# A change to a kernel

A Trainium2 kernel in raw Bass. Each change is traced through the code before it is run; then its result is given, and at the end why.

## The inputs

From the reference program:

~~~python
D_MODEL = 1024
BATCH = 1
SEQ = 1024
DEPTH = 2
CHUNK = 64
N_MIXERS = 2
N_SB_LAYERS = (DEPTH + 1) // 2
N_CV_LAYERS = DEPTH // 2
SB_HEADS = 16
SB_HEAD_DIM = D_MODEL // SB_HEADS
Q_BLOCK = 128
CONV_WIDTH = 31
N_EXPERTS = 16
N_GROUPS = 4
EXPERTS_PER_GROUP = N_EXPERTS // N_GROUPS
TOP_K = 2
D_EXPERT = 512
EXPERT_BLOCK = 256
NORM_EPS = 1e-6
kernel_name = "hybrid_stickbreak_conformer_groupmoe"
_drawn_inputs = setup_inputs
def setup_inputs(seed: int = 0) -> dict:
    key = jax.random.key(seed)
    ks = jax.random.split(key, 24)
    D, F, E = D_MODEL, D_EXPERT, N_EXPERTS
    nrm = lambda k, shape, s: jax.random.normal(k, shape, jnp.float32) * s
    return {
        "x": nrm(ks[0], (BATCH, SEQ, D), 1.0),
        "c": nrm(ks[1], (BATCH, D), 1.0),
        "norm1_g": 1.0 + nrm(ks[2], (DEPTH, D), 0.02),
        "norm2_g": 1.0 + nrm(ks[3], (DEPTH, D), 0.02),
        "w_ada": nrm(ks[4], (DEPTH, D, 6 * D), 0.5 * D ** -0.5),
        "b_ada": nrm(ks[5], (DEPTH, 6 * D), 0.02),
        "sb_w_qkv": nrm(ks[6], (N_SB_LAYERS, D, 3 * D), D ** -0.5),
        "sb_w_o": nrm(ks[7], (N_SB_LAYERS, D, D), D ** -0.5),
        "cv_w_in": nrm(ks[8], (N_CV_LAYERS, D, 2 * D), D ** -0.5),
        "cv_b_in": nrm(ks[9], (N_CV_LAYERS, 2 * D), 0.02),
        "cv_w_dw": nrm(ks[10], (N_CV_LAYERS, CONV_WIDTH, D), CONV_WIDTH ** -0.5),
        "cv_b_dw": nrm(ks[11], (N_CV_LAYERS, D), 0.02),
        "cv_ln_g": 1.0 + nrm(ks[12], (N_CV_LAYERS, D), 0.02),
        "cv_ln_b": nrm(ks[13], (N_CV_LAYERS, D), 0.02),
        "cv_w_out": nrm(ks[14], (N_CV_LAYERS, D, D), D ** -0.5),
        "cv_b_out": nrm(ks[15], (N_CV_LAYERS, D), 0.02),
        "w_router": nrm(ks[16], (D, E), D ** -0.5),
        "b_router": nrm(ks[17], (E,), 0.01),
        "moe_w_gate": nrm(ks[18], (DEPTH, E, D, F), D ** -0.5),
        "moe_w_up": nrm(ks[19], (DEPTH, E, D, F), D ** -0.5),
        "moe_w_down": nrm(ks[20], (DEPTH, E, F, D), F ** -0.5),
        "final_g": 1.0 + nrm(ks[21], (D,), 0.02),
    }
def setup_inputs(seed=0):
    import zlib
    import numpy as np
    out = dict(_drawn_inputs(seed))
    spreads = {}
    factors = {'cv_b_in': 4.233,
     'cv_b_dw': 3.283,
     'cv_ln_g': 3.633,
     'cv_ln_b': 4.353,
     'cv_b_out': 3.555,
     'final_g': 2.75}
    for name, (base, spread) in spreads.items():
        noise = np.random.default_rng([zlib.crc32(name.encode()), seed]).standard_normal(out[name].shape)
        drawn = base * np.exp(spread * noise) if base else spread * noise
        out[name] = __import__('jax').numpy.asarray(drawn.astype(out[name].dtype))
    for name, factor in factors.items():
        out[name] = (out[name] * factor).astype(out[name].dtype)
    return out
~~~

## The kernel

This version passes the check below. Parts that the changes do not touch are left out, as marked.

~~~python
from contextlib import ExitStack
import concourse.bass as bass
from concourse import mybir
P = 128
T, D, F, E = 1024, 1024, 512, 16
HEADS, HD = 16, 64
TT, DC = T // P, D // P
GROUPS, EPG = 4, 4
CW = 31
EPS = 1e-6
PIECE = DC * 512
# ... lines 12 to 20 stand in the diff
PE_CHUNKS = (5, 6, 7)
TURNED = [(0, c) for c in range(DC)] + [(1, c) for c in (0, 1, 5, 6, 7, 2, 3, 4)]
VECTOR_CHUNKS = 2 * DC - len(PE_CHUNKS)
# ... lines 24 to 26 left out
def trunk(nc, x, c_col, b_ada, final_g, vec_cols, b_out, b_router, w_router, w_ada, w_qkv, w_o, w_in, w_out,
          w_gate_up, w_down, out):
    f32, i32 = mybir.dt.float32, mybir.dt.int32
    ALU, ACT, AX = mybir.AluOpType, mybir.ActivationFunctionType, mybir.AxisListType
    ds = bass.ds
    mod_dram = nc.dram_tensor("mod_rows", (2 * 6 * D,), f32, kind="Internal").ap()
    h_dram = [nc.dram_tensor(f"h_rows{l}", (T, D), f32, kind="Internal").ap() for l in range(2)]
    y_dram = [nc.dram_tensor(f"expert_rows{l}", (MAXBLK * UNIT, D), f32, kind="Internal").ap() for l in range(2)]
    ctx = ExitStack()
    with ctx:
        def sb(name, shape, dt=f32):
            return ctx.enter_context(nc.sbuf_tensor(name, shape, dt))
        def sem(name):
            return ctx.enter_context(nc.semaphore(name))
        xq = sb("xq", [P, TT, DC, P])
        kv = sb("kv", [P, 4 * PIECE])
        hT = sb("hT", [P, DC, T])
        ring = sb("ring", [P, 3, PIECE])
        bcA, bcB, bcC = sb("bcA", [P, D]), sb("bcB", [P, D]), sb("bcC", [P, D])
        pbuf = sb("pbuf", [P, 2, D + 2])
# ... lines 47 to 53 stand in the diff
        modc = sb("modc", [P, 4, 2, DC])
        cond = sb("cond", [P, DC])
        wr = sb("wr", [P, DC, 32])
        brt = sb("brt", [P, E])
        ss, rstd = sb("ss", [P, TT]), sb("rstd", [P, TT])
        tokid, tile_first = sb("tokid", [P, TT]), sb("tile_first", [P, TT])
# ... lines 60 to 70 stand in the diff
        b_in_c, w_dw_c = cols[:, 8:24], cols[:, 24:24 + 248].rearrange("p (c k) -> p c k", c=DC)
        b_dw_c, ln_g_c, ln_b_c = cols[:, 272:280], cols[:, 280:288], cols[:, 288:296]
        norm_c = cols[:, 296:296 + 4 * DC]
        hbuf = [pbuf[:, 0, 0:D], pbuf[:, 1, 0:D], bcA[:, :], bcB[:, :]]
        def hrow(n, t):
            return kv[:, D * t:D * (t + 1)] if n == 1 else hbuf[t % 4]
        vslot = [kv[:, (2 + u) * PIECE:(3 + u) * PIECE] for u in range(2)]
        bias = oT[:, :, :].rearrange("p c t -> p (c t)").rearrange("p (u n) -> p u n", u=2)
# ... lines 79 to 90 left out
        b_gated = kv[:, o_:o_ + D]
        o_ += FIRST * D
        usig = kv[:, o_:o_ + 2 * WIDTH[0]].rearrange("p (b t) -> p b t", b=2)
        cv_pe = kv[:, o_:o_ + len(PE_CHUNKS) * WIDTH[1]].rearrange("p (b t) -> p b t", t=WIDTH[1])
        o_ += 2 * WIDTH[0]
        cv = kv[:, o_:o_ + 2 * WIDTH[0]].rearrange("p (b t) -> p b t", b=2)
# ... lines 97 to 106 stand in the diff
        hots = hflat[:, 4608:8192].bitcast(mybir.dt.bfloat16)
        low_hot = hots[:, 0:2 * TT * P].rearrange("p (n q) -> p n q", q=P)
        high_hot, high_row, high_tile = (
            hots[:, 2 * TT * (P + k * TABLE):2 * TT * (P + (k + 1) * TABLE)].rearrange("p (n b) -> p n b", b=TABLE)
            for k in range(3))
        def tmp(n, w=E):
            return spare[:, n * P:n * P + TT * w].rearrange("p (t e) -> p t e", t=TT)
# ... lines 114 to 120 stand in the diff
        ada_first = [sem(f"ada_first{n}") for n in range(FIRST_ADA)]
        ada_loaded = [sem(f"ada_loaded{u}") for u in range(2)]
        bias_loaded = [sem(f"bias_loaded{u}") for u in range(2)]
        row_stored = [sem(f"row_stored{u}") for u in range(2)]
        ada_used, ada_row, row_turned = sem("ada_used"), sem("ada_row"), sem("row_turned")
        bias_zeroed, ada_step, ada_summed, ada_reduced, row_kept = (
            sem("bias_zeroed"), sem("ada_step"), sem("ada_summed"), sem("ada_reduced"), sem("row_kept"))
        bc_loaded, gate_loaded, modc_loaded, modc_made = (sem("bc_loaded"), sem("gate_loaded"), sem("modc_loaded"),
                                                          sem("modc_made"))
        root_done = sem("root_done")
        sq_done, h_made, h_turned, h_kept, h_kept2 = (sem("sq_done"), sem("h_made"), sem("h_turned"), sem("h_kept"),
                                                      sem("h_kept2"))
        h_stored = [sem(f"h_stored{b}") for b in range(4)]
# ... lines 134 to 138 left out
        oT_kept, wo_done, wo_scaled, x_again, x_made = (sem("oT_kept"), sem("wo_done"), sem("wo_scaled"),
                                                        sem("x_again"), sem("x_made"))
        cv_loaded = [sem(f"cv_loaded{k}") for k in range(3)]
        values_done, gates_done, usig_done, u_done, conv_done = (
            sem("values_done"), sem("gates_done"), sem("usig_done"), sem("u_done"), sem("conv_done"))
        conv_turned, conv_kept, diag_made, taps_summed, taps_kept = (
            sem("conv_turned"), sem("conv_kept"), sem("diag_made"), sem("taps_summed"), sem("taps_kept"))
        act_step, ln_root, ln_scaled, bn_made, normed, turned_back, ln_done = (
            sem("act_step"), sem("ln_root"), sem("ln_scaled"), sem("bn_made"), sem("normed"), sem("turned_back"),
            sem("ln_done"))
        out_done, out_kept, out_read, out_used = sem("out_done"), sem("out_kept"), sem("out_read"), sem("out_used")
        both = lambda name: [sem(f"{name}{l}") for l in range(2)]
        scT_made = both("scT_made")
# ... lines 152 to 159 stand in the diff
            both("up_done"), both("silu_done"), both("ha_made"), both("ha_turned"), both("haT_kept"))
# ... lines 161 to 167 stand in the diff
        MOD = [(0, 0, 1, 2), (0, 3, 4, 5), (1, 0, 1, 2), (1, 3, 4, 5)]
        def qk_bank(n):
# ... lines 170 to 208 left out
        def _(sp):
# ... lines 210 to 224 left out
            for j in range(8):
                if j < 3:
                    sp.wait_ge(ada_used, (2, 3, 4)[j])
                else:
                    sp.wait_ge(proj_done, (4, 8, 12, 16, 32)[j - 3])
                sp.dma_start(ring[:, j % 3, :], w_qkv[j] if j < 6 else w_o[j - 6]).then_inc(at_loaded[j % 3], 16)
                if j == 2:
                    for u in range(2):
                        sp.dma_start(vslot[u], w_ada[FIRST_ADA + u]).then_inc(ada_loaded[u], 16)
                if 2 <= j <= 4:
                    with sp.Fori(*((1, 4), (4, 7), (7, REST_ADA // 2))[j - 2]) as i:
                        for u in range(2):
                            sp.wait_ge(ada_summed, 2 * i + u - 1)
                            sp.dma_start(vslot[u], w_ada[ds(2 * i + u + FIRST_ADA, 1)].rearrange("a p n -> (a p) n")
                                         ).then_inc(ada_loaded[u], 16)
            for l in range(2):
# ... lines 241 to 259 stand in the diff
            first_expert(0, 0, 2)
            sp.wait_ge(wo_done, 2 * TT)
            for k in range(2):
                first_expert(0, 0, k)
            sp.wait_ge(h_turned, 2 * TT)
            for b in range(4):
                sp.wait_ge(h_stored[b], 16 * TT // 4)
# ... lines 267 to 269 left out
            for j in range(10):
                if j >= 3:
                    sp.wait_ge(gates_done if j % 2 else values_done, 2 * (j - 1) if j % 2 else 2 * (j - 2))
# ... lines 273 to 280 left out
            sp.wait_ge(out_used, FIRST)
            first_expert(1, 1, 2)
            experts(1)
            for t in range(TT):
                sp.wait_ge(final_made, t + 1)
                sp.dma_start(out[t * P:(t + 1) * P, :], pbuf[:, t % 2, 0:D]).then_inc(out_stored[t % 2], 16)
            for b in range(2):
                sp.wait_ge(out_stored[b], 16 * TT // 2)
        @block.gpsimd
        def _(pool):
            nc.gpsimd.memset(ident[:, :], 0.0)
            nc.gpsimd.memset(upper[:, :], 1.0)
# ... lines 293 to 299 stand in the diff
            nc.gpsimd.affine_select(out=ident[:, :], in_=ident[:, :], compare_op=ALU.not_equal, fill=1.0, base=0,
# ... lines 301 to 308 stand in the diff
                                    pattern=[[1, P]], channel_multiplier=-1).then_inc(const_made, 1)
            for n, (pattern, base, mul, width) in enumerate((([[P, TT]], 0, 1, TT), ([[0, TT], [-1, GROUPS]], GROUPS, 0,
                                                              TT * GROUPS), ([[0, TT], [-1, E]], E, 0, TT * E))):
                if n:
                    pool.wait_ge(dve_step, n)
                nc.gpsimd.iota(iota_i[:, 0:width], pattern=pattern, base=base, channel_multiplier=mul).then_inc(
                    const_made, 1)
            def load_modc(n):
                l, shift, scale, gate = MOD[n]
                with nc.allow_non_contiguous_dma("a vector by its chunks, to columns"):
                    pool.dma_start(modc[:, n, 0, :], mod_col(l, shift)).then_inc(modc_loaded, 16)
# ... lines 320 to 330 stand in the diff
            pool.wait_ge(bias_zeroed, 1)
            for n in range(REST_ADA + 2):
# ... lines 333 to 348 left out
            for qb in range(TT):
                if qb:
                    pool.wait_ge(sq_done, TT + qb)
                pool.dma_start(bcB[:, :], x[qb * P:(qb + 1) * P, :]).then_inc(x_again, 16)
# ... lines 353 to 393 stand in the diff
                    for k in range(2):
                        pool.indirect_dma_start(
                            out=ygat[t % 4][:, k, :], out_offset=None, in_=y_dram[l],
                            in_offset=bass.IndirectOffsetOnAxis(ap=dest[:, k, t:t + 1], axis=0)
                        ).then_inc(y_gathered[l][t % 4], 16)
            for t in range(TT - 1):
                store_h(1, t)
# ... lines 401 to 414 stand in the diff
            act.wait_ge(cols_loaded, 64)
            nc.scalar.activation(cond[:, :], ccol, ACT.Silu).then_inc(cond_made, 1)
# ... lines 417 to 421 left out
            def roots(n, t, tiles=1):
                nc.scalar.activation(rstd[:, t:t + tiles], ss[:, t:t + tiles], ACT.Sqrt, bias=eps[:, :],
                                     scale=1.0 / D).then_inc(root_done, tiles)
            def norm_keep(n, t):
                act.wait_ge(h_turned, TT * n + t + 1)
                for c in range(4):
                    ins = nc.scalar.activation(hT[:, c, t * P:(t + 1) * P],
                                               bank(turn_bank(n, t))[:, c * P:(c + 1) * P], ACT.Identity,
                                               bias=modc[:, n, 0, c:c + 1], scale=modc[:, n, 1, c:c + 1])
# ... lines 431 to 449 left out
            for cc in range(16):
# ... lines 451 to 454 left out
                src = bank(qk_bank(cc), 2)
# ... lines 456 to 467 left out
            def omegas(p, u):
# ... lines 469 to 472 left out
                nc.scalar.activation(omega[:, u, 0:w], z_of(p, u)[:, 0:w], ACT.Sigmoid,
                                     scale=-HD ** -0.5).then_inc(omega_done, 1)
            def betas(p, u):
# ... lines 476 to 478 left out
                nc.scalar.activation(beta[:, u, 0:w], z_of(p, u)[:, 0:w], ACT.Sigmoid,
                                     scale=HD ** -0.5).then_inc(sig_done, 1)
# ... lines 481 to 516 left out
            roots(1, 0, TT - 1)
            def moe(l):
# ... lines 519 to 538 stand in the diff
            act.wait_ge(modc_made, 4)
            for t in range(TT):
# ... lines 541 to 544 left out
            def gate(i):
# ... lines 546 to 549 left out
                nc.scalar.activation(in_parts(h, usig[:, i % 2, 0:WIDTH[h]]), parts(h, gates_bank(i)), ACT.Sigmoid,
                                     bias=b_in_c[:, 8 + c:9 + c]).then_inc(usig_done, 1)
# ... lines 552 to 571 left out
            def keep_taps(c):
# ... lines 573 to 575 left out
                nc.scalar.activation(cv_pe[:, n, :], bank(2 + n % 2)[:, 0:WIDTH[1]], ACT.Identity,
                                     bias=b_dw_c[:, c:c + 1]).then_inc(taps_kept, 1)
# ... lines 578 to 582 left out
            def normalise(g):
                h = g // FIRST
                row = xt[h][:, g - FIRST * h, :]
                nc.scalar.activation(row, row, ACT.Identity, scale=ln_rstd[:, g:g + 1],
                                     bias=ln_shift[:, g:g + 1]).then_inc(normed, 1)
# ... lines 588 to 687 left out
        def _(dve):
            steps = [0]
            def step(ins):
                steps[0] += 1
                ins.then_inc(dve_step, 1)
                dve.wait_ge(dve_step, steps[0])
# ... lines 694 to 793 left out
            def moe(l):
# ... lines 795 to 841 left out
                dest_f, slot_f = dest[:, :, :].rearrange("p k t -> p (k t)"), spare[:, 18 * P:18 * P + 4 * TT].rearrange(
                    "p (h n) -> p h n", h=2)
                nb, cum, zero = (spare[:, (14 + n) * P:(14 + n) * P + E] for n in range(3))
                step(V.memset(zero, 0.0))
# ... lines 846 to 857 stand in the diff
                                     nb.unsqueeze(1).to_broadcast([P, TT, E]), ALU.add))
                for k, m in enumerate((m0, m1)):
                    step(V.tensor_tensor(a, b, m, ALU.mult))
                    step(V.tensor_reduce(one(11)[:, :, 0], a, AX.X, ALU.add))
                    step(V.tensor_copy(dest[:, k, :], one(11)[:, :, 0]))
                step(V.tensor_single_scalar(slot_i[:, 0, :], dest_f, UNIT - 1, ALU.bitwise_and))
                step(V.tensor_single_scalar(slot_i[:, 1, :], dest_f, UNIT.bit_length() - 1, ALU.arith_shift_right))
                step(V.tensor_copy(slot_f, slot_i[:, :, :]))
                V.tensor_tensor(low_hot, lane[:, :].unsqueeze(1).to_broadcast([P, 2 * TT, P]),
                                slot_f[:, 0, :].unsqueeze(2).to_broadcast([P, 2 * TT, P]), ALU.is_equal)
                step(V.tensor_tensor(high_hot, lane[:, 0:TABLE].unsqueeze(1).to_broadcast([P, 2 * TT, TABLE]),
                                     slot_f[:, 1, :].unsqueeze(2).to_broadcast([P, 2 * TT, TABLE]), ALU.is_equal))
                V.tensor_scalar(high_row, high_hot, tokid[:, 0:1], None, ALU.mult).then_inc(hot_made[l], 1)
                for k in range(2):
                    V.tensor_tensor(high_tile[:, TT * k:TT * (k + 1), :], high_hot[:, TT * k:TT * (k + 1), :],
# ... lines 873 to 879 stand in the diff
                    step(V.tensor_reduce(wts[:, k, :], a, AX.X, ALU.add))
                step(V.tensor_tensor(one(11)[:, :, 0], wts[:, 0, :], wts[:, 1, :], ALU.add))
                step(V.reciprocal(one(11)[:, :, 0], one(11)[:, :, 0]))
                for k in range(2):
# ... lines 884 to 912 stand in the diff
                                            ALU.add))
                V.scalar_tensor_tensor(xtile(t), ygat[t % 4][:, 1, :], wts[:, 1, t:t + 1], xtile(t), ALU.mult,
                                       ALU.add).then_inc(x_added[l], 1)
# ... lines 916 to 919 left out
            dve.wait_ge(const_made, 6)
            V.tensor_copy(lane[:, :], iota_i[:, :])
            moe(0)
            for t in range(TT + 2):
                if t < TT:
                    combine(0, t)
                if 1 <= t <= TT:
                    norm_scale(2, t - 1)
# ... lines 928 to 934 stand in the diff
                ins = V.tensor_tensor(xtile(t), xtile(t), b_gated, ALU.add)
            step(ins)
            def gated(i):
# ... lines 938 to 940 left out
                at = CW - 1 + WIDTH[0] * h
                V.scalar_tensor_tensor(in_parts(h, u_all[:, c, at:at + WIDTH[h]]), parts(h, values_bank(i)),
                                       b_in_c[:, c:c + 1], in_parts(h, usig[:, i % 2, 0:WIDTH[h]]), ALU.add,
                                       ALU.mult).then_inc(u_done, 1)
# ... lines 945 to 1028 left out
        def _(pe):
# ... lines 1030 to 1173 left out
            def moe(l):
# ... lines 1175 to 1181 left out
                mm(bank(5)[:, 0:P], ones[:, :], run[:, 0:P], start=False, stop=True)
                mm(bank(5)[:, P:P + E], ones[:, :], run[:, P:P + E], start=True, stop=True).then_inc(counted[l], 1)
                pe.wait_ge(hot_made[l], 3)
                for n in range(2 * TT):
                    mm(bank(6)[:, 0:TABLE], low_hot[:, n, :], high_row[:, n, :], start=(n == 0), stop=False)
# ... lines 1187 to 1238 stand in the diff
            for t in range(TT - 2, TT):
                turn(1, t)
# ... lines 1241 to 1245 left out
            def gated_input(i, part):
# ... lines 1247 to 1251 left out
                for b in range(2 - h):
                    at = WIDTH[0] * h + w * b
# ... lines 1254 to 1258 left out
            def turn_chunk(n):
                h, c = TURNED[n]
                if h and c in PE_CHUNKS:
                    pe.wait_ge(taps_kept, c - PE_CHUNKS[0] + 1)
                    src = cv_pe[:, c - PE_CHUNKS[0], :]
                else:
                    pe.wait_ge(conv_done, DC * h + c + 1)
                    src = cv[:, (DC * h + c) % 2, :]
# ... lines 1267 to 1271 left out
            def sum_taps(c, taps):
# ... lines 1273 to 1278 left out
                for k in taps:
                    at = WIDTH[0] + k
# ... lines 1281 to 1390 left out
    def gate_up(gate, up):
        halves = [v.reshape(-1, DC, P, 2, 2, P) for v in (gate, up)]
        w = np.stack(halves, axis=5).transpose(0, 3, 2, 1, 4, 5, 6)
        return np.ascontiguousarray(w).reshape(-1, P, DC * 512)
# ... lines 1395 to 1424 left out
~~~

## The check

Each version is built for the chip and then run in the instruction-level simulator with its race detector on. The run must end, and the outputs must be finite and agree with the reference within bounds. A version can fail by a data race, a semaphore race, a deadlock, NaN or inf, wrong values, a read of memory that it has not written, or a refusal by the build. The simulator fills memory that was never written with NaN and refuses most reads of bytes that still belong to an earlier tile. The race detector takes semaphore waits and drains, with what follows from them, as order. Queue order serves between TensorE's matmuls and transposes, except in the row-tile case below; on another engine it does not order a compute instruction's write after an earlier compute instruction's read, whatever the distance. It also counts as data races, when nothing orders them, two engines on one PSUM bank and 32-partition quadrant, reads included; two matmuls from different row tiles of one tiling mode into one bank and quadrant; and two Pool instructions in which different Q7 cores both read or both write the same 16 partitions, the cores being counted from each operand's start partition. A wait on an engine's compute instruction covers its earlier compute instructions. Most reads of SBUF or PSUM bytes last written under another tensor's name are refused, padding included.

## Change 1, to the kernel above

~~~diff
--- before.py
+++ after.py
@@ -12,9 +12,12 @@
 ADA = 12
 FIRST_ADA = 4
 REST_ADA = 2 * ADA - FIRST_ADA
-UNIT = 64
-MAXBLK = (2 * T + E * (UNIT - 1)) // UNIT + 1
-TABLE = MAXBLK + 2
+UNIT = 32
+QUARTERS = P // UNIT
+MINBLK = 2
+MAXBLK = 2 * T // UNIT + MINBLK * (E - 2)
+TABLE = MAXBLK + 4
+QUARTER = D // QUARTERS
 FIRST = 5
 TILES = (FIRST, TT - FIRST)
 WIDTH = (P * FIRST, T - P * FIRST)
@@ -47,7 +50,7 @@
         oT = sb("oT", [P, DC, P])
         ident, ones, upper = sb("ident", [P, P]), sb("ones", [P, P]), sb("upper", [P, P])
         identb, maskb = sb("identb", [P, P], mybir.dt.bfloat16), sb("maskb", [P, P], mybir.dt.bfloat16)
-        eps = sb("eps", [P, 1])
+        eps, table_ahead = sb("eps", [P, 1]), sb("table_ahead", [P, 2])
         lane = sb("lane", [P, P])
         iota_i = sb("iota_i", [P, P], i32)
         cols = sb("cols", [P, 296 + 4 * DC])
@@ -60,11 +63,11 @@
         pref_e, pref_g = sb("pref_e", [P, TT, E]), sb("pref_g", [P, TT, GROUPS])
         dest = sb("dest", [P, 2, TT], i32)
         wts = sb("wts", [P, 2, TT])
-        bounds = sb("bounds", [1, E + 1], i32)
+        bounds = sb("bounds", [1, E + 2], i32)
         slot_i = sb("slot_i", [P, 2, 2 * TT], i32)
         slot_tok = sb("slot_tok", [P, TABLE], i32)
-        idx_now = sb("idx_now", [P, 1], i32)
-        high_half = sb("high_half", [P, 1])
+        idx_now = sb("idx_now", [P, 2], i32)
+        quarter_of = sb("quarter_of", [P, 1])
         ln_sum, ln_mean, ln_var, ln_rstd, ln_shift = (sb(f"ln_{k}", [P, TT]) for k in ("sum", "mean", "var", "rstd", "shift"))
         bn_part, bn_all = sb("bn_part", [P, 2, 6]), sb("bn_all", [P, TILES[1], 2])
         ccol = cols[:, 0:8]
@@ -97,10 +100,11 @@
         y_new = kv[:, o_:o_ + D]
         scT = oT[:, 0:2, :]
         hflat = hT[:, :, :].rearrange("p c t -> p (c t)")
-        xg, xT = hflat[:, 0:512], hflat[:, 512:1024].rearrange("p (c t) -> p c t", c=DC)
-        sg, ha = hflat[:, 1024:1280], hflat[:, 1280:1536]
-        haT = hflat[:, 1536:1792].rearrange("p (f j t) -> p f j t", f=2, j=2)
-        yo = hflat[:, 1792:2304]
+        xg = [hflat[:, QUARTER * u:QUARTER * (u + 1)] for u in range(2)]
+        xs = hflat[:, 768:768 + QUARTER]
+        xT = hflat[:, 512:768].rearrange("p (c t) -> p c t", c=DC)
+        sg, ha, haT = hflat[:, 1024:1152], hflat[:, 1152:1280], hflat[:, 1280:1408]
+        yo_all = hflat[:, 1792:1792 + 2 * QUARTER]
         wset = [[ring[:, k, :] for k in range(3)], [kv[:, k * PIECE:(k + 1) * PIECE] for k in range(3)]]
         spare = kv[:, 3 * PIECE:4 * PIECE]
         ygat = [kv[:, 2 * D * b:2 * D * (b + 1)].rearrange("p (k d) -> p k d", k=2) for b in range(4)]
@@ -114,7 +118,7 @@
         ps = ctx.enter_context(nc.psum_tensor("ps", [P, 8 * 512], f32))
         def bank(b, n=1):
             return ps[:, 512 * b:512 * (b + n)]
-        const_made = sem("const_made")
+        const_made, quarters_made = sem("const_made"), sem("quarters_made")
         x_loaded, cols_loaded = [sem(f"x_loaded{h}") for h in range(2)], sem("cols_loaded")
         cond_made = sem("cond_made")
         zeros_made = sem("zeros_made")
@@ -152,8 +156,8 @@
         logits_done, score_done, picked, counted, hot_made = (
             both("logits_done"), both("score_done"), both("picked"), both("counted"), both("hot_made"))
         bounds_made, table_summed, table_made = both("bounds_made"), both("table_summed"), both("table_made")
-        w_loaded = [[[sem(f"w_loaded{l}{s}{k}") for k in range(3)] for s in range(2)] for l in range(2)]
-        warmed = sem("warmed")
+        w_loaded = [[sem(f"w_loaded{s}{k}") for k in range(3)] for s in range(2)]
+        warmed, idx_made, x_ready = sem("warmed"), both("idx_made"), both("x_ready")
         x_gathered, x_turned, x_turned2, xT_kept, xT_kept2 = (
             both("x_gathered"), both("x_turned"), both("x_turned2"), both("xT_kept"), both("xT_kept2"))
         up_done, silu_done, ha_made, ha_turned, haT_kept = (
@@ -161,7 +165,7 @@
         down_done, y_kept = both("down_done"), both("y_kept")
         stored = both("stored")
         y_gathered = [[sem(f"y_gathered{l}{b}") for b in range(4)] for l in range(2)]
-        x_added = both("x_added")
+        x_added, rows_stored, y_stored = both("x_added"), both("rows_stored"), both("y_stored")
         dve_step = sem("dve_step")
         final_made, out_stored = sem("final_made"), [sem(f"out_stored{b}") for b in range(2)]
         block = ctx.enter_context(nc.Block())
@@ -241,19 +245,19 @@
                 sp.wait_ge(stored[l], 16)
             def first_expert(l, s, k):
                 src = w_down[l * E + s] if k == 2 else w_gate_up[2 * (l * E + s) + k]
-                sp.dma_start(wset[s][k], src).then_inc(w_loaded[l][s][k], 16)
+                sp.dma_start(wset[s][k], src).then_inc(w_loaded[s][k], 16)
             def experts(l):
                 sp.wait_ge(bounds_made[l], 1)
                 with sp.Fori(1, E // 2) as i:
                     for s in range(2):
                         ends = sp.value_load(bounds[0:1, ds(2 * i + s - 1, 1)], min_val=1, max_val=MAXBLK)
-                        sp.wait_ge(up_done[l], 2 * ends)
+                        sp.wait_ge(up_done[l], ends)
                         for k in range(2):
                             sp.dma_start(wset[s][k], w_gate_up[ds(4 * i + 2 * s + 2 * l * E + k, 1)].rearrange(
-                                "a p n -> (a p) n")).then_inc(w_loaded[l][s][k], 16)
+                                "a p n -> (a p) n")).then_inc(w_loaded[s][k], 16)
                         sp.wait_ge(down_done[l], ends)
                         sp.dma_start(wset[s][2], w_down[ds(2 * i + s + l * E, 1)].rearrange("a p n -> (a p) n")
-                                     ).then_inc(w_loaded[l][s][2], 16)
+                                     ).then_inc(w_loaded[s][2], 16)
                 ends = sp.value_load(bounds[0:1, E - 1:E], min_val=1, max_val=MAXBLK)
                 sp.wait_ge(down_done[l], ends)
             sp.wait_ge(av_done, PAIRS)
@@ -293,7 +297,7 @@
             nc.gpsimd.memset(ones[:, :], 1.0)
             nc.gpsimd.memset(maskb[:, :], 0.0)
             nc.gpsimd.memset(eps[:, :], EPS)
-            nc.gpsimd.memset(high_half[:, :], 1.0)
+            nc.gpsimd.memset(quarter_of[:, :], 3.0)
             nc.gpsimd.memset(identb[:, :], 0.0)
             nc.gpsimd.memset(pbuf[:, :, D:D + 2], 1.0).then_inc(const_made, 1)
             pool.wait_ge(const_made, 1)
@@ -301,8 +305,11 @@
                                     pattern=[[-1, P]], channel_multiplier=1)
             nc.gpsimd.affine_select(out=maskb[:, :], in_=maskb[:, :], compare_op=ALU.is_gt, fill=-1e30, base=0,
                                     pattern=[[-1, P]], channel_multiplier=1)
-            nc.gpsimd.affine_select(out=high_half[:, :], in_=high_half[:, :], compare_op=ALU.is_ge, fill=0.0, base=-UNIT,
-                                    pattern=[[0, 1]], channel_multiplier=1)
+            for q in (3, 2, 1):
+                nc.gpsimd.affine_select(out=quarter_of[:, :], in_=quarter_of[:, :], compare_op=ALU.is_ge,
+                                        fill=float(q - 1), base=-UNIT * q, pattern=[[0, 1]], channel_multiplier=1
+                                        ).then_inc(quarters_made, 1)
+                pool.wait_ge(quarters_made, 4 - q)
             nc.gpsimd.affine_select(out=identb[:, :], in_=identb[:, :], compare_op=ALU.not_equal, fill=1.0, base=0,
                                     pattern=[[-1, P]], channel_multiplier=1)
             nc.gpsimd.affine_select(out=upper[:, :], in_=upper[:, :], compare_op=ALU.is_gt, fill=0.0, base=0,
@@ -320,11 +327,11 @@
                     pool.dma_start(modc[:, n, 1, :], mod_col(l, scale)).then_inc(modc_loaded, 16)
             def load_gate(l, j):
                 pool.dma_start(bcC[:, :], mod_row(l, j)).then_inc(gate_loaded, 16)
-            def load_gate_halves(l, j):
-                for h in range(2):
-                    at = (6 * l + j) * D + 512 * h
-                    pool.dma_start(bcC[UNIT * h:UNIT * h + UNIT, 0:512],
-                                   mod_dram[at:at + 512].partition_broadcast(UNIT)).then_inc(gate_loaded, 16)
+            def load_gate_quarters(l, j):
+                for q in range(QUARTERS):
+                    at = (6 * l + j) * D + QUARTER * q
+                    pool.dma_start(bcC[UNIT * q:UNIT * (q + 1), 0:QUARTER],
+                                   mod_dram[at:at + QUARTER].partition_broadcast(UNIT)).then_inc(gate_loaded, 16)
             def store_h(n, t):
                 pool.wait_ge(h_made, TT * n + t + 1)
                 pool.dma_start(h_dram[n // 2][t * P:(t + 1) * P, :], hrow(n, t)).then_inc(h_stored[t % 4], 16)
@@ -353,41 +360,47 @@
                 if qb in (3, 4):
                     if qb == 3:
                         pool.wait_ge(zeros_made, 1)
-                    pool.dma_start(y_dram[qb - 3][E * UNIT:, :].rearrange("(b p) d -> p b d", p=P),
-                                   ring[:, 2, 0:D].unsqueeze(1).to_broadcast([P, (MAXBLK - E) * UNIT // P, D])).then_inc(
+                    pool.dma_start(y_dram[qb - 3][MINBLK * E * UNIT:, :].rearrange("(b p) d -> p b d", p=P),
+                                   ring[:, 2, 0:D].unsqueeze(1).to_broadcast([P, (MAXBLK - MINBLK * E) * UNIT // P, D])).then_inc(
                                        stored[qb - 3], 16)
             def moe(l):
                 for b in range(4):
                     pool.wait_ge(h_stored[b], 16 * TT // 4 * (l + 1))
-                nc.gpsimd.memset(idx_now[:, :], 0)
+                nc.gpsimd.memset(idx_now[:, :], 0).then_inc(idx_made[l], 1)
                 pool.wait_ge(score_done[l], 1)
-                pool.drain()
+                pool.wait_ge(idx_made[l], 1)
                 pool.indirect_dma_start(
-                    out=xg, out_offset=None, in_=h_dram[l].rearrange("t (h d) -> (t h) d", h=2),
+                    out=xg[0], out_offset=None, in_=h_dram[l].rearrange("t (q d) -> (t q) d", q=QUARTERS),
                     in_offset=bass.IndirectOffsetOnAxis(ap=idx_now[:, 0:1], axis=0)).then_inc(warmed, 16)
                 pool.wait_ge(warmed, 16 * l + 16)
                 pool.wait_ge(table_made[l], 1)
                 if l:
                     pool.dma_start(bcA[:, :], final_g.partition_broadcast(P)).then_inc(bc_loaded, 16)
-                def gather(b):
-                    nc.gpsimd.tensor_copy(idx_now[:, :], slot_tok[:, ds(b, 1)])
-                    pool.drain()
+                def gather(u):
                     pool.indirect_dma_start(
-                        out=xg, out_offset=None, in_=h_dram[l].rearrange("t (h d) -> (t h) d", h=2),
-                        in_offset=bass.IndirectOffsetOnAxis(ap=idx_now[:, 0:1], axis=0)).then_inc(x_gathered[l], 16)
+                        out=xg[u], out_offset=None, in_=h_dram[l].rearrange("t (q d) -> (t q) d", q=QUARTERS),
+                        in_offset=bass.IndirectOffsetOnAxis(ap=idx_now[:, u:u + 1], axis=0)).then_inc(x_gathered[l], 16)
+                for u in range(2):
+                    nc.gpsimd.tensor_copy(idx_now[:, u:u + 1], slot_tok[:, u:u + 1]).then_inc(idx_made[l], 1)
+                    pool.wait_ge(idx_made[l], u + 2)
+                    gather(u)
+                pairs = pool.value_load(bounds[0:1, E + 1:E + 2], min_val=1, max_val=(MAXBLK + 1) // 2)
+                pool.wait_ge(x_gathered[l], 16)
+                nc.gpsimd.tensor_copy(xs, xg[0]).then_inc(idx_made[l], 1)
+                nc.gpsimd.tensor_copy(idx_now[:, 0:1], slot_tok[:, 2:3]).then_inc(idx_made[l], 1)
+                pool.wait_ge(idx_made[l], 5)
                 gather(0)
-                pool.wait_ge(x_turned2[l], 1)
-                gather(1)
-                blocks = pool.value_load(bounds[0:1, E:E + 1], min_val=1, max_val=MAXBLK)
-                with pool.Fori(0, blocks) as b:
-                    pool.wait_ge(x_turned2[l], b + 2)
-                    gather(b + 2)
-                    pool.wait_ge(y_kept[l], b + 2)
-                    for h in range(2):
-                        pool.dma_start(y_dram[l][ds(b * UNIT, UNIT), 512 * h:512 * h + 512],
-                                       yo[UNIT * h:UNIT * h + UNIT, :]).then_inc(stored[l], 16)
-                    pool.wait_ge(x_gathered[l], 16 * b + 48)
-                    pool.wait_ge(stored[l], 32 * b + 48)
+                with pool.Fori(0, pairs) as i:
+                    for u in (1, 0):
+                        n = 2 * i + 2 - u
+                        pool.wait_ge(x_gathered[l], 16 * n + 16)
+                        pool.wait_ge(x_turned2[l], n)
+                        nc.gpsimd.tensor_copy(idx_now[:, u:u + 1], slot_tok[:, ds(n + 2, 1)])
+                        nc.gpsimd.tensor_copy(xs, xg[u]).then_inc(x_ready[l], 1)
+                        pool.wait_ge(table_made[l], 1)
+                        pool.wait_ge(x_ready[l], n)
+                        gather(u)
+                pool.wait_ge(rows_stored[l], 1)
                 for t in range(TT):
                     if t >= 4:
                         pool.wait_ge(x_added[l], t - 3)
@@ -401,14 +414,14 @@
             nc.gpsimd.iota(iota_i[:, :], pattern=[[0, P // UNIT], [1, UNIT]], base=0, channel_multiplier=0).then_inc(const_made, 1)
             pool.wait_ge(x_made, 2 * TT)
             store_h(1, TT - 1)
-            load_gate_halves(0, 5)
+            load_gate_quarters(0, 5)
             moe(0)
             load_gate(1, 2)
             pool.dma_start(b_gated, b_out.partition_broadcast(P)).then_inc(bc_loaded, 16)
             for t in range(TT):
                 store_h(3, t)
             pool.wait_ge(out_used, TT)
-            load_gate_halves(1, 5)
+            load_gate_quarters(1, 5)
             moe(1)
         @block.scalar
         def _(act):
@@ -519,20 +532,34 @@
                 keep_scores(l, 1)
                 def keep(b):
                     act.wait_ge(x_turned[l], b + 1)
-                    for j in range(2):
-                        for h in range(2):
-                            c = 4 * h + j
-                            ins = nc.scalar.activation(xT[:, c, :], bank(4)[:, P * j + UNIT * h:P * j + UNIT * h + UNIT],
-                                                       ACT.Identity, bias=modc[:, 2 * l + 1, 0, c:c + 1],
-                                                       scale=modc[:, 2 * l + 1, 1, c:c + 1])
+                    for q in range(QUARTERS):
+                        c = 2 * q
+                        ins = nc.scalar.activation(xT[:, c, :], bank(4)[:, UNIT * q:UNIT * (q + 1)],
+                                                   ACT.Identity, bias=modc[:, 2 * l + 1, 0, c:c + 1],
+                                                   scale=modc[:, 2 * l + 1, 1, c:c + 1])
                     ins.then_inc(xT_kept[l], 1)
+                def silu(b):
+                    act.wait_ge(up_done[l], b + 1)
+                    nc.scalar.activation(sg, bank(0)[:, 0:P], ACT.Silu).then_inc(silu_done[l], 1)
+                def store(b, half):
+                    act.wait_ge(y_kept[l], b + 2)
+                    for q in range(QUARTERS):
+                        act.dma_start(y_dram[l][ds(b * UNIT, UNIT), QUARTER * q:QUARTER * (q + 1)],
+                                      yo_all[UNIT * q:UNIT * (q + 1), ds(half * QUARTER, QUARTER)]
+                                      ).then_inc(y_stored[l], 16)
                 keep(0)
-                blocks = act.value_load(bounds[0:1, E:E + 1], min_val=1, max_val=MAXBLK)
-                with act.Fori(0, blocks) as b:
-                    for f in range(2):
-                        act.wait_ge(up_done[l], 2 * b + f + 1)
-                        nc.scalar.activation(sg[:, P * f:P * f + P], bank(f)[:, 0:P], ACT.Silu).then_inc(silu_done[l], 1)
+                blocks = act.value_load(bounds[0:1, E:E + 1], min_val=MINBLK * E, max_val=MAXBLK)
+                silu(0)
+                keep(1)
+                with act.Fori(1, blocks) as b:
+                    silu(b)
                     keep(b + 1)
+                    store(b - 1, (b + 1) & 1)
+                store(blocks - 1, (blocks + 1) & 1)
+                pairs = act.value_load(bounds[0:1, E + 1:E + 2], min_val=1, max_val=(MAXBLK + 1) // 2)
+                act.wait_ge(x_gathered[l], 32 * pairs + 48)
+                act.wait_ge(y_stored[l], 16 * QUARTERS * blocks)
+                nc.scalar.activation(table_ahead[:, l:l + 1], eps[:, :], ACT.Sqrt).then_inc(rows_stored[l], 1)
             act.wait_ge(x_made, 2 * TT)
             square(1, TT - 1)
             roots(1, TT - 1)
@@ -846,12 +873,14 @@
                 step(V.tensor_scalar(slot_i[:, 0, :], bank(5)[:, P:P + E], float(UNIT - 1), None, ALU.add))
                 step(V.tensor_single_scalar(slot_i[:, 1, :], slot_i[:, 0, :], UNIT.bit_length() - 1,
                                             ALU.arith_shift_right))
-                step(V.tensor_scalar(nb, slot_i[:, 1, :], 1.0, None, ALU.max))
+                step(V.tensor_scalar(nb, slot_i[:, 1, :], float(MINBLK), None, ALU.max))
                 step(V.tensor_tensor_scan(cum, nb, zero, 0.0, ALU.add, ALU.add))
                 V.memset(bounds[:, :], 0).then_inc(y_kept[l], 1)
                 V.tensor_tensor(nb, cum, nb, ALU.subtract).then_inc(dve_step, 1)
                 steps[0] += 1
                 dve.wait_ge(dve_step, steps[0])
+                step(V.tensor_scalar(slot_i[0:1, 0, 0:1], cum[0:1, E - 1:E], 1.0, None, ALU.add))
+                step(V.tensor_single_scalar(bounds[:, E + 1:E + 2], slot_i[0:1, 0, 0:1], 1, ALU.arith_shift_right))
                 V.tensor_copy(bounds[:, 1:E + 1], cum[0:1, :]).then_inc(bounds_made[l], 1)
                 step(V.tensor_scalar(nb, nb, float(UNIT), None, ALU.mult))
                 step(V.tensor_tensor(b, bank(5)[:, 0:P].rearrange("p (t e) -> p t e", t=TT),
@@ -873,7 +902,7 @@
                                     tile_first[:, :].unsqueeze(2).to_broadcast([P, TT, TABLE]),
                                     ALU.mult).then_inc(hot_made[l], 1)
                 dve.wait_ge(table_summed[l], 1)
-                V.tensor_scalar(slot_tok[:, :], bank(6)[:, 0:TABLE], 2.0, high_half[:, 0:1], ALU.mult,
+                V.tensor_scalar(slot_tok[:, :], bank(6)[:, 0:TABLE], float(QUARTERS), quarter_of[:, 0:1], ALU.mult,
                                 ALU.add).then_inc(table_made[l], 1)
                 for k, m in enumerate((m0, m1)):
                     step(V.tensor_tensor(a, sc, m, ALU.mult))
@@ -884,29 +913,41 @@
                     step(V.tensor_tensor(wts[:, k, :], wts[:, k, :], one(11)[:, :, 0], ALU.mult))
                 def keep(b):
                     dve.wait_ge(x_turned2[l], b + 1)
-                    for j in range(2):
-                        for h in range(2):
-                            c = 4 * h + 2 + j
-                            ins = V.tensor_scalar(xT[:, c, :], bank(5)[:, P * j + UNIT * h:P * j + UNIT * h + UNIT],
-                                                  modc[:, 2 * l + 1, 1, c:c + 1], modc[:, 2 * l + 1, 0, c:c + 1],
-                                                  ALU.mult, ALU.add)
+                    for q in range(QUARTERS):
+                        c = 2 * q + 1
+                        ins = V.tensor_scalar(xT[:, c, :], bank(5)[:, UNIT * q:UNIT * (q + 1)],
+                                              modc[:, 2 * l + 1, 1, c:c + 1], modc[:, 2 * l + 1, 0, c:c + 1],
+                                              ALU.mult, ALU.add)
                     ins.then_inc(xT_kept2[l], 1)
+                def gated_half(b):
+                    dve.wait_ge(silu_done[l], b + 1)
+                    V.tensor_tensor(ha, sg, bank(0)[:, P:2 * P], ALU.mult).then_inc(ha_made[l], 1)
+                def keep_ha(b):
+                    dve.wait_ge(ha_turned[l], b + 1)
+                    V.tensor_copy(haT, bank(2)[:, 0:P]).then_inc(haT_kept[l], 1)
+                def keep_y(b, half):
+                    dve.wait_ge(down_done[l], b + 1)
+                    V.tensor_tensor(yo_all[:, ds(half * QUARTER, QUARTER)], bank(6)[:, 0:QUARTER],
+                                    bcC[:, 0:QUARTER], ALU.mult).then_inc(y_kept[l], 1)
                 keep(0)
-                dve.wait_ge(gate_loaded, 48 * (l + 1))
-                blocks = dve.value_load(bounds[0:1, E:E + 1], min_val=1, max_val=MAXBLK)
-                with dve.Fori(0, blocks) as n:
-                    for f in range(2):
-                        dve.wait_ge(silu_done[l], 2 * n + f + 1)
-                        V.tensor_tensor(ha[:, P * f:P * f + P], sg[:, P * f:P * f + P], bank(f)[:, P:2 * P],
-                                        ALU.mult).then_inc(ha_made[l], 1)
-                        if f:
-                            keep(n + 1)
-                        dve.wait_ge(ha_turned[l], 2 * n + f + 1)
-                        V.tensor_copy(haT[:, f, :, :].rearrange("p j t -> p (j t)"), bank(2 + f)[:, 0:P]
-                                      ).then_inc(haT_kept[l], 1)
-                    dve.wait_ge(stored[l], 32 * n + 16)
-                    dve.wait_ge(down_done[l], n + 1)
-                    V.tensor_tensor(yo, bank(6), bcC[:, 0:512], ALU.mult).then_inc(y_kept[l], 1)
+                dve.wait_ge(gate_loaded, 80 * (l + 1))
+                blocks = dve.value_load(bounds[0:1, E:E + 1], min_val=MINBLK * E, max_val=MAXBLK)
+                gated_half(0)
+                keep(1)
+                keep_ha(0)
+                for b in (1, 2):
+                    gated_half(b)
+                    keep(b + 1)
+                    keep_y(b - 1, (b + 1) % 2)
+                    keep_ha(b)
+                with dve.Fori(0, blocks - 3) as b:
+                    gated_half(b + 3)
+                    keep(b + 4)
+                    dve.wait_ge(y_stored[l], 16 * QUARTERS * b + 16 * QUARTERS)
+                    keep_y(b + 2, b & 1)
+                    keep_ha(b + 3)
+                dve.wait_ge(y_stored[l], 16 * QUARTERS * (blocks - 2))
+                keep_y(blocks - 1, (blocks + 1) & 1)
             def combine(l, t):
                 dve.wait_ge(y_gathered[l][t % 4], 32 * (t // 4 + 1))
                 step(V.scalar_tensor_tensor(xtile(t), ygat[t % 4][:, 0, :], wts[:, 0, t:t + 1], xtile(t), ALU.mult,
@@ -928,7 +969,7 @@
                 if t >= 2:
                     norm_keep(2, t - 2)
             dve.wait_ge(bc_loaded, 16)
-            dve.wait_ge(gate_loaded, 64)
+            dve.wait_ge(gate_loaded, 96)
             V.memset(u_all[:, :, 0:CW - 1], 0.0)
             step(V.tensor_tensor(b_gated, b_gated, bcC[:, :], ALU.mult))
             for t in range(TT):
@@ -1187,52 +1228,63 @@
                     ins = mm(bank(6)[:, 0:TABLE], low_hot[:, n, :], high_tile[:, n, :], start=False,
                              stop=(n == 2 * TT - 1))
                 ins.then_inc(table_summed[l], 1)
-                def turn_rows(b):
-                    pe.wait_ge(x_gathered[l], 16 * b + 16)
-                    for f in range(2):
-                        for j in range(2):
-                            ins = nc.tensor.transpose(bank(4 + f)[:, j * P:(j + 1) * P],
-                                                      xg[:, (2 * f + j) * P:(2 * f + j + 1) * P], ident[:, :])
-                        ins.then_inc((x_turned, x_turned2)[f][l], 1)
-                turn_rows(0)
-                with pe.Fori(0, E // 2) as i:
+                def turn_rows():
+                    for j in range(2):
+                        nc.tensor.transpose(bank(4 + j)[:, 0:P], xs[:, P * j:P * (j + 1)], ident[:, :]
+                                            ).then_inc((x_turned, x_turned2)[j][l], 1)
+                def gate_up(b, s):
+                    pe.wait_ge(xT_kept[l], b + 1)
+                    pe.wait_ge(xT_kept2[l], b + 1)
+                    for c in range(DC):
+                        for q in range(QUARTERS):
+                            ins = mm(bank(0)[UNIT * q:UNIT * (q + 1), 0:2 * P], xT[:, c, :],
+                                     wset[s][q // 2][:, 512 * c + 256 * (q % 2):512 * c + 256 * (q % 2) + 256],
+                                     start=(c == 0), stop=(c == DC - 1), skip_group_check=True)
+                    ins.then_inc(up_done[l], 1)
+                def turn_ha(b):
+                    pe.wait_ge(ha_made[l], b + 1)
+                    nc.tensor.transpose(bank(2)[:, 0:P], ha, ident[:, :]).then_inc(ha_turned[l], 1)
+                def down(b, s):
+                    pe.wait_ge(haT_kept[l], b + 1)
+                    pe.wait_ge(y_kept[l], b + 1)
+                    for f in range(QUARTERS):
+                        for q in range(QUARTERS):
+                            ins = mm(bank(6)[UNIT * q:UNIT * (q + 1), 0:QUARTER], haT[:, UNIT * f:UNIT * (f + 1)],
+                                     wset[s][2][:, D * f + QUARTER * q:D * f + QUARTER * (q + 1)],
+                                     start=(f == 0), stop=(f == QUARTERS - 1), skip_group_check=True)
+                    ins.then_inc(down_done[l], 1)
+                def expert(i, s, very_first=False):
+                    first = pe.value_load(bounds[0:1, ds(2 * i + s, 1)], min_val=0, max_val=MAXBLK)
+                    end = pe.value_load(bounds[0:1, ds(2 * i + s + 1, 1)], min_val=MINBLK, max_val=MAXBLK)
+                    for k in range(2):
+                        pe.wait_ge(w_loaded[s][k], 16 * (E // 2) * l + 16 + 16 * i)
+                    if very_first:
+                        gate_up(0, s)
+                        pe.wait_ge(x_ready[l], 1)
+                        turn_rows()
+                        turn_ha(0)
+                    else:
+                        gate_up(first, s)
+                        pe.wait_ge(x_ready[l], first + 1)
+                        turn_rows()
+                        down(first - 1, 1 - s)
+                        turn_ha(first)
+                    with pe.Fori(first + 1, end) as b:
+                        gate_up(b, s)
+                        pe.wait_ge(x_ready[l], b + 1)
+                        turn_rows()
+                        pe.wait_ge(w_loaded[s][2], 16 * (E // 2) * l + 16 + 16 * i)
+                        down(b - 1, s)
+                        turn_ha(b)
+                pe.wait_ge(idx_made[l], 4)
+                turn_rows()
+                expert(0, 0, very_first=True)
+                expert(0, 1)
+                with pe.Fori(1, E // 2) as i:
                     for s in range(2):
-                        wd = wset[s][2]
-                        first = pe.value_load(bounds[0:1, ds(2 * i + s, 1)], min_val=0, max_val=MAXBLK)
-                        end = pe.value_load(bounds[0:1, ds(2 * i + s + 1, 1)], min_val=1, max_val=MAXBLK)
-                        def down(f, j):
-                            for t in range(2):
-                                ins = mm(bank(6)[UNIT * t:UNIT * t + UNIT, :], haT[:, f, j, :],
-                                         wd[:, D * (2 * j + f) + 512 * t:D * (2 * j + f) + 512 * t + 512],
-                                         start=(f == 0 and j == 0), stop=(f == 1 and j == 1), skip_group_check=True)
-                            return ins
-                        def turn_ha(b, f):
-                            pe.wait_ge(ha_made[l], 2 * b + f + 1)
-                            nc.tensor.transpose(bank(2 + f)[:, 0:P], ha[:, P * f:P * f + P], ident[:, :]
-                                                ).then_inc(ha_turned[l], 1)
-                        with pe.Fori(first, end) as b:
-                            pe.wait_ge(xT_kept[l], b + 1)
-                            pe.wait_ge(xT_kept2[l], b + 1)
-                            pe.wait_ge(w_loaded[l][s][0], 16 * i + 16)
-                            pe.wait_ge(w_loaded[l][s][1], 16 * i + 16)
-                            for f in range(2):
-                                for c in range(DC):
-                                    for t in range(2):
-                                        ins = mm(bank(f)[UNIT * t:UNIT * t + UNIT, 0:2 * P], xT[:, c, :],
-                                                 wset[s][t][:, 512 * c + 256 * f:512 * c + 256 * f + 256],
-                                                 start=(c == 0), stop=(c == DC - 1), skip_group_check=True)
-                                ins.then_inc(up_done[l], 1)
-                            turn_ha(b, 0)
-                            turn_rows(b + 1)
-                            pe.wait_ge(w_loaded[l][s][2], 16 * i + 16)
-                            pe.wait_ge(haT_kept[l], 2 * b + 1)
-                            pe.wait_ge(y_kept[l], b + 1)
-                            down(0, 0)
-                            turn_ha(b, 1)
-                            down(0, 1)
-                            pe.wait_ge(haT_kept[l], 2 * b + 2)
-                            down(1, 0)
-                            down(1, 1).then_inc(down_done[l], 1)
+                        expert(i, s)
+                last = pe.value_load(bounds[0:1, E:E + 1], min_val=MINBLK * E, max_val=MAXBLK)
+                down(last - 1, 1)
             for t in range(TT - 2):
                 turn(1, t)
             logits(1, 0)
~~~

### Trace

1. Hunks in order:
   - Constants: `UNIT` 64→32, `QUARTERS`=4, `MINBLK`=2, `MAXBLK`=64+28=92, `TABLE`=96, `QUARTER`=256.
   - Tiles: `table_ahead`, `bounds` [1,18], `idx_now` [P,2], `quarter_of`; new `hflat` views `xg`, `xs`, `xT`, `sg`, `ha`, `haT`, `yo_all`.
   - Semaphores `quarters_made`, `idx_made`, `x_ready`, `rows_stored`, `y_stored`; `w_loaded` shared by both layers.
   - SP: weight waits. Pool: `quarter_of`, gate quarters, zero fill, gather loop. ACT: keep, silu and the stores.
   - DVE: bounds, the table's scale, a pipelined expert loop. PE: expert loop in four column tiles, banks 0, 2, 4, 5, 6.

2. Is `MAXBLK` enough? Each of two experts can hold 1024 rows, 32 blocks each, and 14 others take 2 blocks: 64+28=92. An expert with more than 32 rows rounds up by under one block, so no other split exceeds this. The Pool loop's last `n` is 2·46=92 and reads `slot_tok` column 94, below 96.

3. Do the views fit? `hots` has 3584·2=7168 bf16 elements; 16·(128+3·96)=6656 are needed. `xg` takes 0:512, `xT` 512:768, `xs` 768:1024, `sg`, `ha`, `haT` 1024:1408, `yo_all` 1792:2304. They are disjoint.

4. `quarter_of`: memset 3, then `base=-UNIT * q` with fill q−1. q=3 leaves 3 for p≥96 and 2 elsewhere; q=2 gives 1 below 64; q=1 gives 0 below 32. Each select waits for its predecessor through `quarters_made`. Correct.

5. Zero fill: rows 1024 to 2944, 60·32/128=15 groups, which the broadcast covers. At least 32 blocks are computed, so the rest below row 1024 is written too.

6. Table building with the new `UNIT`. `dest` is a row number, up to 92·32−1. The low part is `UNIT - 1` masked, 0..31, and the high part is shifted by 5, 0..91. `low_hot` compares the low part with all 128 entries of `lane`; `high_hot` compares the high part with `lane[:, 0:TABLE]`, now 96 entries. What does `lane` hold?

7. `lane` is `V.tensor_copy(lane[:, :], iota_i[:, :])` after `dve.wait_ge(const_made, 6)`. Increment 6 is the iota `pattern=[[0, P // UNIT], [1, UNIT]], base=0, channel_multiplier=0`; the earlier five are the memsets, the `upper` select and three iotas. With `UNIT`=32 the pattern is [[0,4],[1,32]]: 0..31 four times over. That suits `low_hot`, which needs each row repeated per quarter.

8. For `high_hot`, entry b of `lane[:, 0:96]` is b mod 32. With 64 the row ran 0..63 and `TABLE` was 50, so entry b was b; now that ends at 32. A slot in block 5 sets columns 5, 37 and 69. A slot in block 40 sets none, since no entry equals 40. No printed line rewrites `lane` between the copy and its use.

9. Consequence: column 32 of `bank(6)` repeats column 0, column 33 column 1, and so on. 2048 rows over 32 give at least 64 blocks, so at least half the blocks are affected on any input. Block 40 gathers the tokens of block 8 and runs them through its own expert. Yet `dest` still sends the combine to row 40·32+r. Most tokens therefore receive another token's expert output. Indices stay within 0..4095 after `float(QUARTERS)` and `quarter_of`, so nothing is out of bounds and all values are finite.

10. Do the expert waits still close? `idx_made`: memset 1, copies 2 and 3, `xs` 4, index 5; PE waits 4 before the first `turn_rows()`. Pool at i=0: n=1 waits `x_turned2` 1, met by that first turn, then raises `x_ready` to 1 and `gate_up(0)` is followed by turn 2. PE makes blocks+1 turns; the last Pool wait is 2·pairs ≤ blocks+1. `x_gathered` ends at 16·(3+2·pairs), which is `32 * pairs + 48`. No hang here.

11. PSUM: `gate_up(b)` writes bank 0 after `turn_ha(b-1)` waited `ha_made`, which follows silu and the product. Banks 4 and 5 are rewritten only after `gate_up` waited both kept semaphores. `down(b)` waits `y_kept` b+1, so block b−1's read of bank 6 is over; `turn_ha` reuses bank 2 after `haT_kept`. All four output quarters are column tiles of the same full row range, so no row-tile pair arises.

12. Weights: `expert` waits 128·l+16+16i, matching eight loads per slot and layer. SP reloads gate/up after `up_done` ends and down after `down_done` ends; the last down of an expert sits at the start of the next one, whose weights are already coming. `MINBLK`=2 guarantees the inner loop that waits for `w_loaded[s][2]`. Gate counts: 16+64=80, then 96, then 160. These agree.

13. Shared DMA semaphores. Pool issues `gather(0)` and `gather(1)`, both adding to `x_gathered`, then waits 16; later it waits 32 with the third gather in flight. Likewise DVE waits `y_stored` 64(b+1) before overwriting the half that store b reads, while ACT may already have issued store b+1, since it waits only on `y_kept`. The Trainium skill (DMA) warns that two DMAs in flight on one semaphore can meet a wait between them. So a semaphore race is possible; whether the detector treats same-queue DMAs as ordered is not shown. The printed kernel does give some in-flight DMAs separate semaphores (`ada_first`, `h_stored`), so the risk is real.

14. Remaining: `sg` is rewritten by silu(b) only after `ha_made` of b−1; `xs` after both turns on PE; `bounds` column 17 is written before the `bounds_made` increment. `rows_stored` follows full waits on gathers and stores. These are ordered.

15. Weighing: step 8 is certain on every schedule, and damages at least half the blocks. Step 13 would be reported earlier if the detector counts per-engine completions, but that rests on the detector. The forecast is finite wrong values, with a semaphore race as the main alternative.

Verdict before the run: it gives wrong values (chance of passing: 4 in 100).

### Result

The version failed with a semaphore race.

~~~text
SemaphoreRace: Pool (I-605) waits for semaphore $210 x_gathered0 >= 16, which can be met by Pool (I-589) (incremented it to 16) and also by Pool (I-594) (incremented it to 32): on hardware the wait may pass after either.
~~~

## Trying a fix

Step 13: `x_gathered0 >= 16` at I-605 can be met by I-589 or I-594, two unordered gathers; `y_stored` has the same slip. Each next DMA needs the earlier count first; that takes no new semaphore. Step 8's `lane` fault remains and is mended too.

~~~diff
--- before.py
+++ after.py
@@ -384,10 +384,12 @@
                     nc.gpsimd.tensor_copy(idx_now[:, u:u + 1], slot_tok[:, u:u + 1]).then_inc(idx_made[l], 1)
                     pool.wait_ge(idx_made[l], u + 2)
+                    if u:
+                        pool.wait_ge(x_gathered[l], 16)
                     gather(u)
                 pairs = pool.value_load(bounds[0:1, E + 1:E + 2], min_val=1, max_val=(MAXBLK + 1) // 2)
-                pool.wait_ge(x_gathered[l], 16)
                 nc.gpsimd.tensor_copy(xs, xg[0]).then_inc(idx_made[l], 1)
                 nc.gpsimd.tensor_copy(idx_now[:, 0:1], slot_tok[:, 2:3]).then_inc(idx_made[l], 1)
                 pool.wait_ge(idx_made[l], 5)
+                pool.wait_ge(x_gathered[l], 32)
                 gather(0)
                 with pool.Fori(0, pairs) as i:
@@ -400,4 +402,5 @@
                         pool.wait_ge(table_made[l], 1)
                         pool.wait_ge(x_ready[l], n)
+                        pool.wait_ge(x_gathered[l], 16 * n + 32)
                         gather(u)
                 pool.wait_ge(rows_stored[l], 1)
@@ -412,5 +415,5 @@
             for t in range(TT - 1):
                 store_h(1, t)
-            nc.gpsimd.iota(iota_i[:, :], pattern=[[0, P // UNIT], [1, UNIT]], base=0, channel_multiplier=0).then_inc(const_made, 1)
+            nc.gpsimd.iota(iota_i[:, :], pattern=[[1, P]], base=0, channel_multiplier=0).then_inc(const_made, 1)
             pool.wait_ge(x_made, 2 * TT)
             store_h(1, TT - 1)
@@ -544,4 +547,5 @@
                 def store(b, half):
                     act.wait_ge(y_kept[l], b + 2)
+                    act.wait_ge(y_stored[l], 16 * QUARTERS * b)
                     for q in range(QUARTERS):
                         act.dma_start(y_dram[l][ds(b * UNIT, UNIT), QUARTER * q:QUARTER * (q + 1)],
@@ -893,6 +897,8 @@
                 step(V.tensor_single_scalar(slot_i[:, 1, :], dest_f, UNIT.bit_length() - 1, ALU.arith_shift_right))
                 step(V.tensor_copy(slot_f, slot_i[:, :, :]))
-                V.tensor_tensor(low_hot, lane[:, :].unsqueeze(1).to_broadcast([P, 2 * TT, P]),
-                                slot_f[:, 0, :].unsqueeze(2).to_broadcast([P, 2 * TT, P]), ALU.is_equal)
+                for q in range(QUARTERS):
+                    V.tensor_tensor(low_hot[:, :, UNIT * q:UNIT * (q + 1)],
+                                    lane[:, 0:UNIT].unsqueeze(1).to_broadcast([P, 2 * TT, UNIT]),
+                                    slot_f[:, 0, :].unsqueeze(2).to_broadcast([P, 2 * TT, UNIT]), ALU.is_equal)
                 step(V.tensor_tensor(high_hot, lane[:, 0:TABLE].unsqueeze(1).to_broadcast([P, 2 * TT, TABLE]),
                                      slot_f[:, 1, :].unsqueeze(2).to_broadcast([P, 2 * TT, TABLE]), ALU.is_equal))
~~~

Gather n+2 is issued after count 16n+32, and store b after 64b, so every uncounted increment follows the counted ones; both buffers stay in use and no wait depends on a later gather. `lane` becomes 0 to 127, while `low_hot` repeats its first 32 entries per quarter. Remaining risks are a left-out use of `lane` and a race in the expert loops that the first stop hid. Chance of passing: 72 in 100.

The patched version ran through, but was refused by a rule of the check.

~~~text
negative_wait: it waits on a semaphore against a negative constant, or a register that may be negative, for which a chip waits for ever: leave such a wait out: ['Activation_tmp_2427', 'Activation_tmp_3067', 'DVE_tmp_4575', 'DVE_tmp_5972']
~~~

### A second try, on top of the first

The first try's semaphore race no longer shows and the run ends, but its patch fell short: `negative_wait` names two Activation and two DVE registers, likely one per layer. On DVE the only printed wait with a subtraction is `16 * QUARTERS * (blocks - 2)`, brought by change 1. On Activation the first try's new wait becomes 64*(b-1) in the loop and 64*(blocks-1) after it. With `blocks` at least 32 none is negative at run time; the subtraction likely leaves that unproved. A repair needs the same order from sums alone. DVE can wait 64*b+128 after `keep_ha(b + 3)`; its last pass, b = blocks-4, gives 64*(blocks-2). ACT can count from 0. The last store needs no wait of its own: its `y_kept` wait follows every DVE wait.

~~~diff
--- before.py
+++ after.py
@@ -547,5 +547,4 @@
                 def store(b, half):
                     act.wait_ge(y_kept[l], b + 2)
-                    act.wait_ge(y_stored[l], 16 * QUARTERS * b)
                     for q in range(QUARTERS):
                         act.dma_start(y_dram[l][ds(b * UNIT, UNIT), QUARTER * q:QUARTER * (q + 1)],
@@ -556,8 +555,9 @@
                 silu(0)
                 keep(1)
-                with act.Fori(1, blocks) as b:
-                    silu(b)
-                    keep(b + 1)
-                    store(b - 1, (b + 1) & 1)
+                with act.Fori(0, blocks - 1) as b:
+                    silu(b + 1)
+                    keep(b + 2)
+                    act.wait_ge(y_stored[l], 16 * QUARTERS * b)
+                    store(b, b & 1)
                 store(blocks - 1, (blocks + 1) & 1)
                 pairs = act.value_load(bounds[0:1, E + 1:E + 2], min_val=1, max_val=(MAXBLK + 1) // 2)
@@ -947,11 +947,11 @@
                     keep_y(b - 1, (b + 1) % 2)
                     keep_ha(b)
+                dve.wait_ge(y_stored[l], 16 * QUARTERS)
                 with dve.Fori(0, blocks - 3) as b:
                     gated_half(b + 3)
                     keep(b + 4)
-                    dve.wait_ge(y_stored[l], 16 * QUARTERS * b + 16 * QUARTERS)
                     keep_y(b + 2, b & 1)
                     keep_ha(b + 3)
-                dve.wait_ge(y_stored[l], 16 * QUARTERS * (blocks - 2))
+                    dve.wait_ge(y_stored[l], 16 * QUARTERS * b + 32 * QUARTERS)
                 keep_y(blocks - 1, (blocks + 1) & 1)
             def combine(l, t):
~~~

No printed wait on `y_stored` subtracts any more. Each `keep_y` still follows the store that read its half, and store b is issued after count 64*b, except the last, which no DVE wait can meet. DVE now waits for store b+1 at the end of a pass; ACT needs only work already made for it, so no cycle arises. The risk left is a register outside these waits that the rule means. Chance of passing: 84 in 100.

The patched version passed the check.

The patched version passed the check; it was not run on a chip. It cures the race but orders more than needed: gather n+2 waits until n+1 has landed, so two gathers no longer overlap, and each store but the last likewise waits for the one before it. A semaphore for each buffer could keep the overlap. No run tested the `lane` hunk alone. "On DVE the only printed wait with a subtraction" is false: `keep_y(blocks - 1, ...)` also reaches a `down_done` wait. "follows every DVE wait" is too wide; it holds for the `y_stored` waits. The message names registers, not waits, so which waits it meant is inferred from the code and the patch.

## Why change 1 failed

A wait for a count is safe when each increment it did not count is ordered after the wait or after the increments it counted. Between these two gathers the check takes semaphore waits as order, not Pool's queue. Before the change `pool.wait_ge(x_turned2[l], 1)` stood between the first two gathers, and PE's `turn_rows(0)` had waited for the first.

A chip could be harmed too: the Trainium skill's DMA page says engines finish independently, so with two DMAs on one semaphore the second's early completions can fill the count while the first has not landed, leaving stale rows in `xg[0]` (not run).

The second run adds a rule: no wait may use a register that may be negative. Here the values of the suspected waits were not negative, since `blocks` is at least 32 and the `b` of ACT's loop at least 1. With the remaining `y_stored` waits written as sums from zero, and the last store's wait left out, the version was accepted.

The trace in hindsight. Step 13 found the pair and the rule, then weakened it with "whether the detector treats same-queue DMAs as ordered is not shown". The check's text names semaphore waits and drains as order, and says that queue order serves between TensorE instructions; the DMA page denies order between DMAs on one queue. Step 15 then ranked step 8 above it. The first two gathers run before any expert output exists, so that pair is met long before the output comparison.

Step 13 was also right to name `y_stored`: by the same rule store b+1 could meet DVE's wait for store b. No run reports it; the patched version orders it.

Step 8's second fault stands: `lane[:, 0:TABLE]` repeats every 32. The patched version removes it with `pattern=[[1, P]]` and compares each quarter of `low_hot` with `lane[:, 0:UNIT]`. Its wrong values were not run. Step 10 counted the `x_gathered` totals correctly, but totals do not show which gather met a wait. No step questioned how `16 * QUARTERS * (blocks - 2)` was written.

To carry over. When a change puts more than one DMA in flight on one semaphore, check at each wait whether every increment it does not count is ordered after the wait or after the increments it counts. If one is ordered after neither, rank that race ahead of a wrong value seen only in the outputs.
